# A change to a kernel

A Trainium2 kernel in Tile. Each change is traced through the code before it is run; then its result is given, and at the end why.

## The inputs

From the reference program:

~~~python
D_MODEL = 1024
BATCH = 1
SEQ = 256
DEPTH = 4
N_MIXERS = 3
BLOCK = 128
N_BUCKETS = 32
MAX_DISTANCE = 128
N_BIAS_CH = 16
DA_HEADS = 8
DA_QK_DIM = 64
DA_V_DIM = 2 * DA_QK_DIM
SB_HEADS = 16
SB_DIM = D_MODEL // SB_HEADS
SW_Q_HEADS = 16
SW_KV_HEADS = 4
SW_DIM = 64
SW_WINDOW = 128
D_FF = 2752
CONV_W = 3
EPS = 1e-6
NEG = -1e30
N_A = (DEPTH + 2) // 3
N_B = (DEPTH + 1) // 3
N_C = DEPTH // 3
DEPTH_2 = 1
D_MIX = D_MODEL
N_ATTN_HEADS = 8
ATTN_HEAD_DIM = 64
D_ATTN = N_ATTN_HEADS * ATTN_HEAD_DIM
D_POOL = D_MIX - D_ATTN
POOL_WINDOWS = (2, 4, 8, 16)
N_POOL_GROUPS = len(POOL_WINDOWS)
POOL_GROUP_DIM = D_POOL // N_POOL_GROUPS
D_IN = 3 * D_ATTN + D_POOL
MOBA_BLOCK = 256
MOBA_TOPK = 3
Q_CHUNK = 32
N_MEM = 256
XA_HEADS = 4
XA_HEAD_DIM = D_MODEL // XA_HEADS
D_FF_2 = 2816
MACARON_WEIGHT = 0.5
RMS_EPS = 1e-6
_drawn_inputs = setup_inputs
def setup_inputs(seed=0):
    out = dict(first_inputs(seed))
    for name, value in second_inputs(seed + 1).items():
        if name != "x":
            out[name + "_2"] = value
    return out
def setup_inputs(seed=0):
    import zlib
    import numpy as np
    out = dict(_drawn_inputs(seed))
    spreads = {}
    factors = {'sw_sinks': 4.658}
    for name, (base, spread) in spreads.items():
        noise = np.random.default_rng([zlib.crc32(name.encode()), seed]).standard_normal(out[name].shape)
        drawn = base * np.exp(spread * noise) if base else spread * noise
        out[name] = __import__('jax').numpy.asarray(drawn.astype(out[name].dtype))
    for name, factor in factors.items():
        out[name] = (out[name] * factor).astype(out[name].dtype)
    return out
~~~

## The kernel

This version passes the check below. Parts that the changes do not touch are left out, as marked.

~~~python
import math
from contextlib import ExitStack, contextmanager
import numpy as np
import concourse.bacc as bacc
import concourse.bass as bass
import concourse.tile as tile
from concourse import bass_utils, mybir
F32 = mybir.dt.float32
F32R = mybir.dt.float32r
AF = mybir.ActivationFunctionType
OP = mybir.AluOpType
AX = mybir.AxisListType
# ... lines 13 to 15 left out
P = 128
T = 256
D = 1024
KT = 8
DEPTH = 4
D_FF = 2752
D_FF2 = 2816
NEG = -1e30
# ... lines 24 to 30 stand in the diff
       "mem_g_2", "xa_post_g_2", "ffn2_pre_g_2", "ffn2_post_g_2"]
)
GAIN_COL = {n: KT * i for i, n in enumerate(GAINS)}
# ... lines 34 to 54 left out
        self.h, self.l, self.done, self.stacked = h, l, set(), stacked
class Net:
    def __init__(self, tc, ctx, A):
        self.tc = tc
        self.nc = tc.nc
        self.A = A
# ... lines 61 to 67 left out
        self.tmp = pool("tmp", 2)
# ... lines 69 to 71 left out
        self.rec = []
# ... lines 73 to 82 left out
        self.lo_engines = "V"
        self.lo_count = 0
        self.bt_bufs = 3
    def dma_to(self, c):
        while self.n_dma <= min(c, N_CHUNKS - 1):
            i = self.n_dma
# ... lines 89 to 95 stand in the diff
            else:
                self.nc.sync.dma_start(out=t, in_=self.A["w"][i])
            self.chunks[i] = t
            self.n_dma += 1
    def split_to(self, u):
        while self.n_split <= min(u, N_UNITS - 1):
            self.dma_to(self.n_split // 2 + 3)
            gen = self.split_next(1024, 4)
            self.spawn(gen, next(gen))
    def split_next(self, step, lag=0):
# ... lines 106 to 108 left out
        hi = self.wsp.tile([P, 1024], F32R, tag="whi", name="whi")
        lo = self.wsp.tile([P, 1024], F32R, tag="wlo", name="wlo")
        e = self.lo_engines[self.lo_count % len(self.lo_engines)]
        self.lo_count += 1
        eng = nc.gpsimd if e == "P" else nc.vector
# ... lines 114 to 122 left out
    def take(self, n=1):
        u, o = divmod(self.pos, 8)
        assert o + n <= 8
        if o <= 4 < o + n or o == 4:
            self.split_to(u + self.AHEAD)
            self.wunits.pop(u - 1, None)
        self.pos += n
        hi, lo = self.wunits[u]
        return hi[:, o * 128:(o + n) * 128], lo[:, o * 128:(o + n) * 128]
# ... lines 132 to 134 left out
    def mm(self, out, lhsT, rhs, start, stop):
        self.nc.tensor.matmul(out, lhsT, rhs, start=start, stop=stop, skip_group_check=True)
    def fm(self, specs, act, kts, first=True, last=True, rows=None):
        ah, al = act.h, act.l
        for kt in kts:
# ... lines 140 to 142 left out
            for out, name, idx, cols, clear in specs:
                hi, lo = self.wblock(name, idx, rw, cols)
# ... lines 145 to 152 left out
    def tm(self, outs, name, idx, cols, act):
        ah, al = act.h, act.l
        n = len(cols) // 128
        shared = n == 2
        for kt in range(KT):
# ... lines 158 to 160 left out
            hi, lo = self.take(n)
            for t in range(2):
                ts = slice(128 * t, 128 * t + 128)
# ... lines 164 to 167 left out
    def spawn(self, gen, delay=0):
        self.side.append([self.pos + delay, gen])
    def tick(self, force=False):
        for item in list(self.side):
            if item in self.side and (force or item[0] <= self.pos):
                try:
                    item[0] = self.pos + next(item[1])
                except StopIteration:
                    self.side.remove(item)
# ... lines 177 to 179 left out
    def ubank(self):
        return self.pu.tile([P, 512], F32, tag="u", name="u")
    def sbank(self):
        return self.psd.tile([P, 512], F32, tag="s", name="s")
# ... lines 184 to 186 left out
    def after(self, later, earlier):
# ... lines 188 to 213 left out
    def sumsq(self, j, src, n=KT, scale=None, key="ss", late=False):
# ... lines 215 to 221 left out
        sq = self.tmp.tile([P, T], F32, tag="sq", name="sq")
# ... lines 223 to 226 left out
        eng = nc.vector if j >= n - 2 else nc.gpsimd
        eng.tensor_tensor(self.acc[key], self.acc[key], sq, OP.add)
    def ones_sum(self, acc):
        ps = self.sbank()
        self.mm(ps[:, :T], self.ones, acc, True, self.late is None)
        if self.late is not None:
            self.mm(ps[:, :T], self.ones, self.late, False, True)
            self.late = None
# ... lines 235 to 241 stand in the diff
        r = self.tmp.tile([P, T], F32, tag="r", name="r")
        assert self.summed.pop(key) == KT
        self.rsqrt_of(r, self.ones_sum(self.acc[key]), 1.0 / D)
        return r
    def start_norm(self, f=None, tok=False, delay=10):
        self.r = self.rq = self.rtok = None
        def gen():
            while self.summed.get("ss") != KT:
                yield 1
            self.r = self.norm_r()
            if f is not None:
                self.rq = self.tmp.tile([P, T], F32, tag="rq", name="rq", bufs=1)
                self.nc.scalar.activation(self.rq, self.r, AF.Copy, scale=f)
            yield 8
            if tok:
                self.rtok = self.tok_r(self.r)
        self.spawn(gen(), delay)
    def tok_r(self, r):
        ps = self.sbank()
# ... lines 261 to 268 left out
    def out_proj(self, name, idx, act, rows, evac, order=tuple(range(KT)), urgent=False):
        cols = [np.arange(128 * c, 128 * c + 128) for c in range(KT)]
        banks = [self.ubank() for _ in range(3)]
# ... lines 272 to 285 left out
        for c in range(4, 6):
            evac(c, at(c))
        if urgent:
            self.order()
        for c in range(6, KT):
            evac(c, self.unit(name, idx, cols[c], act, rows=rows))
    def residual_evac(self, act, g):
        def evac(c, ps):
# ... lines 294 to 323 stand in the diff
        own = slice(64 * j, 64 * j + 64)
        if isinstance(k, tuple):
            ks, kl = k
            parts = [(q[:, j, queries], ks[:, j, keys]), (q[own, j, queries], kl[own, keys])]
        else:
            parts = [(q[own, queries], k[own, keys])]
        for n, (a, b) in enumerate(parts):
# ... lines 331 to 333 left out
    def scores(self, pool, qT, kT, khalf, bt, init):
# ... lines 335 to 337 left out
        ps = [self.sbank(), self.sbank()]
# ... lines 339 to 351 left out
        for j in range(2):
            for t in range(2):
                sl = slice(0, 128) if t == 0 else slice(128, 384)
                c = 2 * j + t
                self.exp_ln(s[:, j, sl], s[:, j, sl], AF.Exp, bias=nm[:, c:c + 1],
                                     accum_out=sm[:, c:c + 1])
# ... lines 358 to 361 left out
    def load_bias(self, pool, kind, chans):
        bt = pool.tile([P, 2, 256], F32, tag="bt", name="bt", bufs=self.bt_bufs)
        c0, c1 = chans
# ... lines 365 to 367 left out
        src = self.bt_d[kind]
        src = src[c0:c1 + 1:c1 - c0]
        self.nc.sync.dma_start(out=bt, in_=src.rearrange("h p c -> p h c"))
        return bt
    def split_from(self, act, j, src):
        nc = self.nc
        h, l = act.h, act.l
        act.done.add(j)
        nc.scalar.activation(h[:, j], src, AF.Copy)
# ... lines 377 to 387 stand in the diff
        a = pool.tile([P, 384], F32, tag="a", name="a")
        for t in range(2):
            sl = slice(0, 128) if t == 0 else slice(128, 384)
# ... lines 391 to 403 stand in the diff
        po = self.sbank()
        o = po[:, 0:T]
# ... lines 406 to 428 stand in the diff
        sh = pool.tile([P, 2, 384], F32R, tag="sh", name="sh")
        sl = pool.tile([P, 2, 384], F32R, tag="sl", name="sl")
        for j in range(2):
            ps = self.sbank()
            self.head_product(ps[:, 0:256], j, q, slice(0, 256), k, slice(0, 128), True)
            self.head_product(ps[:, 256:384], j, q, slice(128, 256), k, slice(128, 256), True)
            nc.vector.tensor_tensor(zm[:, j], ps[:, 0:384], self.sbmask, OP.add)
            nc.scalar.activation(e[:, j], zm[:, j], AF.Abs)
            self.exp_ln(e[:, j], e[:, j], AF.Exp, scale=-1.0)
            self.exp_ln(e[:, j], e[:, j], AF.Ln, bias=1.0)
# ... lines 439 to 445 stand in the diff
        for n, t in enumerate((sh, sl)):
            self.mm(c0, self.tri_r, t[:, :, 0:256], n == 0, False)
            self.mm(c0[:, :, 128:256], self.ones_r, t[:, :, 256:384], False, n == 1)
            self.mm(c1, self.tri_r, t[:, :, 256:384], n == 0, n == 1)
# ... lines 450 to 456 stand in the diff
    def pv_pair(self, oT, b, aT, vv, heads):
        v, vo = vv
        po = self.sbank()
        for j in range(2):
            vs = slice(vo + 64 * heads[j], vo + 64 * heads[j] + 64)
            hs = slice(64 * j, 64 * j + 64)
            self.mm(po[hs, 0:256], v[:, 0, vs], aT[:, j, 0:256], True, False)
            self.mm(po[hs, 128:256], v[:, 1, vs], aT[:, j, 256:384], False, True)
# ... lines 465 to 470 stand in the diff
        else:
            init = lambda j: sinks[:, 2 * j:2 * j + 1]
        s, nm, sm = self.scores(pool, q, k, None, bt, init)
        nxt(b)
        if sinks is not None:
            es = pool.tile([P, 4], F32, tag="es", name="es")
            nc.vector.tensor_tensor(es, sinks, nm, OP.add)
            self.exp_ln(es, es, AF.Exp)
            nc.vector.tensor_tensor(sm, sm, es, OP.add)
        rs = pool.tile([P, 4], F32, tag="rs", name="rs")
        nc.vector.reciprocal(rs, sm)
        for j in range(2):
# ... lines 483 to 495 stand in the diff
    def scaled(self, pool, ps, r, tag, bufs=4):
        t = pool.tile([P, T], F32, tag=tag, name=tag, bufs=bufs)
        self.scaled_ins = self.nc.vector.tensor_tensor(t, ps, r, OP.mult).ins
        return t
    def v_unit(self, vs, i, pool, name, idx, c0, xt, bufs=2):
        bank = self.ubank()
        outs = [bank[:, 0:256], bank[:, 256:512]]
        self.tm(outs, name, idx, np.arange(c0, c0 + 256), xt)
        v = pool.tile([P, 2, 256], F32, tag="v", name="v", bufs=bufs)
# ... lines 505 to 509 left out
        self.spawn(ready(), 5)
    def unit(self, name, idx, cols, act, kts=tuple(range(KT)), rows=None):
        u = self.ubank()
        self.fm([(u[:, :T], name, idx, cols, True)], act, kts, rows=rows)
        return u[:, :T]
    def units(self, name, idx, cols, act, kts=tuple(range(KT)), rows=None):
        us = [self.ubank()[:, :T] for _ in cols]
        self.fm([(u, name, idx, c, True) for u, c in zip(us, cols)], act, kts, rows=rows)
        return us
# ... lines 519 to 535 stand in the diff
                def nxt(b):
                    if b + 2 < 8:
                        self.bts[b + 2] = self.load_bias(pool, 1, SW_HEADS[b + 2])
# ... lines 539 to 545 stand in the diff
                block(0, q0)
                self.v_unit(vs, 0, pool, name, slot, D + 256, xt)
                for b in range(1, 8):
                    block(b, self.unit(name, slot, rows[b], xt))
            else:
                vget = lambda h: vs.get(h // 2) and (vs[h // 2], 128 * (h % 2))
                if layer == 0:
                    self.bts = {}
                    self.spawn(self.bias_tables(pool), 2)
                    banks = [self.ubank(), self.ubank()]
# ... lines 556 to 565 left out
                for h in range(8):
                    cols = [blk(128 * h), blk(D + 128 * h)]
                    if h == 0 and layer == 0:
                        b = self.ubank()
                        q, k = b[:, :T], b[:, T:]
                        self.fm([(q, name, slot, cols[0], True), (k, name, slot, cols[1], False)], xt, range(KT))
                        q, k = self.q_parts(pool, q), self.k_parts(pool, k)
                    elif h == 0:
                        q, k = self.units(name, slot, cols, xt)
                        q, k = self.q_parts(pool, q), self.k_parts(pool, k)
                    else:
# ... lines 577 to 585 stand in the diff
            self.out_proj("w_o", layer, oT, rows, self.residual_evac(xf, "ffn_norm%d" % layer))
        return xf
    def ffn_layer(self, layer, xf, nxt):
        nc = self.nc
        name = "ffn_w_up"
        cv = lambda i, part, tap: self.vec[:, CONV_COL + ((layer * 4 + tap) * N_UP + 2 * i + part):][:, 0:1]
        with ExitStack() as st:
            pool = st.enter_context(self.tc.tile_pool(name="ffn%d" % layer, bufs=2))
            gp = st.enter_context(self.tc.tile_pool(name="ffng%d" % layer, bufs=1))
            gh = gp.tile([P, 22, T], F32R, tag="gh", name="gh")
            gl = gp.tile([P, 21, T], F32R, tag="gl", name="gl")
            ga = Act(gh, gl, (21,))
# ... lines 598 to 604 left out
            banks = [self.ubank(), self.ubank()]
            self.fm([(b[:, p * T:p * T + T], name, layer, cols, p == 0)
                     for b, parts in zip(banks, lead) for p, cols in enumerate(parts)], xf, range(KT))
            for n, i in enumerate(order):
                parts = up_cols(i)
                np_ = len(parts)
                if n < 2:
                    bank = banks[n]
                else:
                    bank = self.ubank()
# ... lines 615 to 642 left out
            rows.append(np.tile(np.arange(128 * 21, D_FF), 2))
            self.lo_engines = "VVP"
            def after(c, ps):
                nc.vector.tensor_tensor(self.x[:, c], self.x[:, c], ps, OP.add)
                nxt(xn, c)
            self.down("ffn_w_down", layer, ga, order, after, rows)
        return xn
    def down(self, name, idx, act, order, after, rows=None):
        act.done.update(range(22))
        cols = [np.arange(128 * c, 128 * c + 128) for c in range(KT)]
        for c, u in enumerate(self.units(name, idx, cols[:2], act, order, rows)):
# ... lines 654 to 660 stand in the diff
            gp = st.enter_context(self.tc.tile_pool(name=tag + "g", bufs=1))
            gh = gp.tile([P, 22, T], F32R, tag="gh", name="gh")
            gl = gp.tile([P, 22, T], F32R, tag="gl", name="gl")
            ga = Act(gh, gl)
            self.lo_engines = "VVP"
            rget()
            names = ["%s_%s_2" % (tag, w) for w in ("w_gate", "w_up")]
            blk = lambda i: np.arange(128 * i, 128 * i + 128)
            banks = [self.ubank(), self.ubank()]
            self.fm([(banks[i][:, p * T:p * T + T], names[p], 0, blk(i), p == 0) for i in range(2) for p in range(2)],
                    xt, range(KT))
            if self.manual:
                self.order({mybir.EngineType.PE})
            for i in range(22):
                if i < 2:
                    bank = banks[i]
                else:
                    bank = self.ubank()
                    for p in range(2):
                        self.fm([(bank[:, p * T:p * T + T], names[p], 0, blk(i), True)], xt, range(KT))
                r = self.r
                u = pool.tile([P, 2, T], F32, tag="u", name="u")
                nc.vector.tensor_tensor(u, bank.rearrange("p (a t) -> p a t", t=T),
                                        r.unsqueeze(1).to_broadcast([P, 2, T]), OP.mult)
                gs = pool.tile([P, T], F32, tag="gs", name="gs")
                self.silu(gs, u[:, 0])
                g = pool.tile([P, T], F32, tag="g", name="g")
                nc.vector.tensor_tensor(g, gs, u[:, 1], OP.mult)
# ... lines 689 to 695 stand in the diff
            self.nc.scalar.activation(self.f[:, c], ps, AF.Copy, scale=gcol(c))
        return after
    def post_apply(self, act, g):
        nc = self.nc
        r = self.norm_r("post")
        yield 2
        def apply(c):
            eng = nc.gpsimd if c % 2 else nc.vector
            eng.tensor_tensor(self.f[:, c], self.f[:, c], r, OP.mult)
            nc.vector.tensor_tensor(self.x[:, c], self.x[:, c], self.f[:, c], OP.add)
        apply(0)
        for c in range(KT):
            if c + 1 < KT:
# ... lines 709 to 722 stand in the diff
            if n < 8:
                if n == 0:
                    def rmem():
                        self.rmem = self.norm_r("mem")
                        yield 6
                        self.rmtok = self.tok_r(self.rmem)
                    self.spawn(rmem(), 0)
                ps = self.unit("xa_wkv_2", 0, np.arange(128 * n, 128 * n + 128), self.mt)
                nc.vector.tensor_tensor(self.mK[:, n], ps, self.rmem, OP.mult)
            elif n % 2 == 0:
                i = (n - 8) // 2
                bank = self.ubank()
                outs = [bank[:, 0:256], bank[:, 256:512]]
                self.tm(outs, "xa_wkv_2", 0, np.arange(D + 256 * i, D + 256 * i + 256), self.mt)
                for t in range(2):
                    nc.scalar.activation(self.mV[:, t, 256 * i:256 * i + 256], outs[t], AF.Copy,
                                         scale=self.rmtok[:, t:t + 1])
    def pool_group(self, pool, oT, g, ps):
# ... lines 741 to 754 left out
        d = pool.tile([P, T], F32, tag="pd", name="pd", bufs=1)
        nc.gpsimd.tensor_tensor(d, src[:, 16:272], ic, OP.mult)
        nc.gpsimd.tensor_tensor(d, d, p[:, 16:272], OP.subtract)
        yield 18
        b = self.sbank()
        y = b[:, :T]
        self.mm(y, self.pool_w[:, g], d, True, True)
# ... lines 762 to 768 stand in the diff
        def nxt(b):
            if b + 2 < 4:
                self.bts[b + 2] = self.load_bias(pool, "alibi", (2 * b + 4, 2 * b + 5))
        for b in range(4):
            c = np.arange(128 * b, 128 * b + 128)
            if b == 0:
                self.start_norm(0.125, True)
                p, q, k = self.units("w_in_2", 0, [1536 + c, c, 512 + c], xt)
                self.spawn(self.pool_group(pool, oT, b, p))
                q = self.scaled(pool, q, self.rq, "q", 3)
                k = self.scaled(pool, k, self.r, "k", 3)
            else:
# ... lines 781 to 787 stand in the diff
        nc = self.nc
        ps = self.sbank()
        for t in range(2):
            for kt in range(2):
                self.mm(ps[:, 256 * t:256 * t + 256], q[kt][:, 128 * t:128 * t + 128], self.mK[:, 2 * h + kt],
                        kt == 0, kt == 1)
# ... lines 794 to 799 left out
        for t in range(2):
            self.exp_ln(s[:, t], ps[:, 256 * t:256 * t + 256], AF.Exp, bias=mx[:, 2 + t:3 + t],
                                 accum_out=sm[:, t:t + 1])
# ... lines 803 to 807 left out
        for kt in range(2):
# ... lines 809 to 825 left out
        self.lo_engines = "VVP"
# ... lines 827 to 832 left out
    def prelude(self, small):
        nc, A, c = self.nc, self.A, self.const
        tile_ = lambda n, s, d=F32: c.tile(s, d, name=n)
# ... lines 836 to 840 left out
        self.rv = small.tile([16, 2, 384], F32, name="rv")
# ... lines 842 to 844 left out
        self.ident = tile_("ident", [P, P])
        self.ones = tile_("ones", [P, P])
        self.ones_r = tile_("ones_r", [P, P], F32R)
        self.tri_r = tile_("tri_r", [P, P], F32R)
        self.eps = tile_("eps", [P, 1])
        self.sbmask = tile_("sbmask", [P, 384])
# ... lines 851 to 857 stand in the diff
            nc.gpsimd.dma_start(out=t, in_=A[n])
        nc.scalar.dma_start(out=self.vec[:, :CONV_COL], in_=A["vec"][:, :CONV_COL])
# ... lines 860 to 866 stand in the diff
        for _ in range(12):
            self.mm(pb[:, 384:512], self.ones, self.ones, True, True)
        self.mm(pb[:16, 0:384], self.rb, self.oh, True, True)
        xt = self.new_act()
        halves = (0 for u in range(4) for _ in self.split_next(512))
        for j in range(KT):
            self.scaled_split(xt, j, self.x[:, j], self.gain("attn_norm0", j))
# ... lines 874 to 879 stand in the diff
        return xt
    def bias_rows(self, pb):
        nc = self.nc
# ... lines 883 to 889 stand in the diff
        self.bts[0] = self.load_bias(pool, 0, (0, 1))
        yield 16
# ... lines 892 to 895 left out
    def window_rows(self):
        self.nc.vector.tensor_tensor(self.rv[:, 1], self.rv[:, 0], self.mk[:, 1], OP.add)
# ... lines 898 to 903 left out
    def small_constants(self):
        nc, A = self.nc, self.A
        nc.vector.tensor_tensor(self.lprod, self.lamt[:, :, 0], self.lamt[:, :, 1], OP.mult)
        ls = self.tmp.tile([P, 4], F32, tag="ls", name="ls", bufs=1)
        ps = self.sbank()
        self.mm(ps[:, 0:4], self.ones[:64], self.lprod, True, True)
        yield 2
        self.exp_ln(ls, ps[:, 0:4], AF.Exp)
        yield 2
        col = lambda g: self.vec[:, GAIN_COL[g]:GAIN_COL[g] + KT]
        for s in range(2):
            li = 0.8 - 0.6 * math.exp(-0.3 * (3 * s))
            nl = self.nlam[:, s:s + 1]
            nc.vector.tensor_tensor(nl, ls[:, 2 * s + 1:2 * s + 2], ls[:, 2 * s:2 * s + 1], OP.subtract)
# ... lines 918 to 925 stand in the diff
            nc.gpsimd.dma_start(out=t, in_=A[n])
        nc.gpsimd.dma_start(out=self.vec[:, CONV_COL:], in_=A["vec"][:, CONV_COL:])
        yield 20
        nc.vector.tensor_copy(self.ones_r, self.ones)
        nc.vector.tensor_copy(self.tri_r, self.tri)
        self.window_rows()
# ... lines 932 to 935 left out
        self.sumsq(j, x, scale=self.gain("final_norm", j), key="fin")
# ... lines 937 to 939 left out
    def final_r(self):
        nc = self.nc
        r = self.norm_r()
        ss = self.ones_sum(self.acc["fin"])
        t = self.tmp.tile([P, T], F32, tag="fin", name="fin", bufs=1)
# ... lines 945 to 957 left out
        self.sched.enter_context(self.tc.manual_schedule(engines=engines) if engines else self.tc.manual_schedule())
    def run(self, out):
        with self.tc.tile_pool(name="small", bufs=1) as small:
            self.order()
            xt = self.prelude(small)
# ... lines 963 to 965 left out
    def body(self, xf, out):
# ... lines 967 to 971 left out
        xt = self.ffn_layer(0, xf, nxt_of(0))
        for layer in range(1, DEPTH):
            xf = self.attn_layer(layer, xt)
            xt = self.ffn_layer(layer, xf, nxt_of(layer))
        with ExitStack() as st:
            b2 = st.enter_context(self.tc.tile_pool(name="b2", bufs=1))
            self.f = b2.tile([P, KT, T], F32, name="f")
            mp = st.enter_context(self.tc.tile_pool(name="mt", bufs=1))
            self.mt = self.new_act("mt", mp)
            def load_mem():
                for j in range(KT):
                    m = mp.tile([P, T], F32, tag="mem", name="mem", bufs=2)
                    nc.sync.dma_start(out=m, in_=self.A["memT"][:, j])
                    yield 8
                    self.scaled_split(self.mt, j, m, self.gain("mem_g_2", j))
# ... lines 987 to 993 stand in the diff
                self.mV = kv.tile([P, 2, D], F32, name="mV")
                xm = self.new_act()
                self.spawn(self.post_apply(xm, "mix_pre_g_2"), 7)
                self.mem_units(0, 8)
                self.drain()
                oT = self.new_act("o", kv)
                with self.tc.tile_pool(name="mix", bufs=2) as pool:
                    self.mix(xm, pool, oT)
# ... lines 1002 to 1004 left out
                self.spawn(self.post_apply(xx, "xa_pre_g_2"), 9)
                self.mem_units(8, 16)
                self.drain()
                oT = self.new_act("o", kv)
                with self.tc.tile_pool(name="xa", bufs=2) as pool:
                    self.xa(xx, pool, oT)
                    self.out_proj("xa_wo_2", 0, oT, None, self.post_evac(lambda c: self.gain("xa_post_g_2", c), True),
# ... lines 1012 to 1020 stand in the diff
    m = np.arange(384)
    dist = 255 - m
# ... lines 1023 to 1026 left out
    bmask = np.ascontiguousarray(np.broadcast_to(np.stack([causal, window]), (16, 2, 384)))
    i = np.arange(P)[:, None]
# ... lines 1029 to 1040 left out
def feature_major(a):
    return np.ascontiguousarray(a.reshape(T, KT, P).transpose(2, 1, 0))
def kernel(**inputs):
    inputs = {n: np.asarray(a) for n, a in inputs.items()}
    f = np.float32
    arrays = constants()
    arrays["xT"] = feature_major(inputs["x"])
# ... lines 1048 to 1053 stand in the diff
        if n[:-1] in ("attn_norm", "ffn_norm"):
            g = inputs[n[:-1]][int(n[-1])]
        else:
            g = inputs[n].reshape(D)
        vec[:, GAIN_COL[n]:GAIN_COL[n] + KT] = g.reshape(KT, P).T
    for layer in range(DEPTH):
        for i in range(22):
            for p, cols in enumerate(up_cols(i)):
# ... lines 1062 to 1064 left out
    vec[:, SUBLN_COL:SUBLN_COL + 2] = inputs["da_subln"].T
    vec[:, PSCALE_COL:PSCALE_COL + 4] = inputs["pool_scale_2"].reshape(4, P).T
    for b in range(8):
        for j in range(2):
            vec[:, SINK_COL + 4 * b + 2 * j:SINK_COL + 4 * b + 2 * j + 2] = inputs["sw_sinks"][0, SW_HEADS[b][j]]
    arrays["vec"] = vec
    nc = bacc.Bacc("TRN2", target_bir_lowering=False, num_devices=1)
    A = {}
# ... lines 1073 to 1079 stand in the diff
    w = np.zeros((N_CHUNKS, P, 2048), f)
    for n, (name, idx, rows, cols) in enumerate(net.rec):
        c, o = divmod(n, 16)
        src = inputs[name][idx]
        part = src[rows] if rows[-1] - rows[0] != 127 else src[rows[0]:rows[0] + 128]
        w[c, :, o * 128:o * 128 + 128] = part[:, cols]
# ... lines 1086 to 1090 stand in the diff
~~~

## The check

Each version is built for the chip and then run in the instruction-level simulator with its race detector on. The run must end, and the outputs must be finite and agree with the reference within bounds. A version can fail by a data race, a semaphore race, a deadlock, NaN or inf, wrong values, a read of memory that it has not written, or a refusal by the build. The simulator fills memory that was never written with NaN and refuses most reads of bytes that still belong to an earlier tile. Tile gives a tile its slot at its first write; tiles of one tag take their slots in the order in which the code first writes them, while other ready work may be reordered; a deadlock over slots is found when the kernel is built. The race detector takes semaphore waits and drains, with what follows from them, as order. Queue order serves between TensorE's matmuls and transposes, except in the row-tile case below; on another engine it does not order a compute instruction's write after an earlier compute instruction's read, whatever the distance. It also counts as data races, when nothing orders them, two engines on one PSUM bank and 32-partition quadrant, reads included; two matmuls from different row tiles of one tiling mode into one bank and quadrant; and two Pool instructions in which different Q7 cores both read or both write the same 16 partitions, the cores being counted from each operand's start partition. A wait on an engine's compute instruction covers its earlier compute instructions. Most reads of SBUF or PSUM bytes last written under another tensor's name are refused, padding included.

## Change 1, to the kernel above

~~~diff
--- before.py
+++ after.py
@@ -24,7 +24,13 @@
 EPS = 1e-6
 N_UNITS = 564
 N_CHUNKS = N_UNITS // 2
-S_DELAY = 9
+PLAN = [
+    dict(scores=14, steps=(12, 8, 1, 6, 2, 10, 1, 10, 2, 2), w_lo="VP", q_hi="A", k_hi="V", q_lo="PP", k_lo="VAA"),
+    dict(scores=15, steps=(26, 10), w_lo="VPP", q_hi="A", k_hi="A", q_lo="PP", k_lo="VVV"),
+    dict(scores=8, steps=(24, 5), w_lo="VP", q_hi="A", k_hi="A", q_lo="VV", k_lo="VAA"),
+    dict(scores=15, steps=(12, 8, 1, 6, 2, 6, 1, 6, 2, 2), w_lo="VPP", q_hi="A", k_hi="A", q_lo="VV", k_lo="VVV"),
+]
+MIX_PLAN = dict(scores=5, steps=(24, 7), w_lo="VVP")
 GAINS = (
     ["attn_norm%d" % i for i in range(DEPTH)] + ["ffn_norm%d" % i for i in range(DEPTH)]
     + ["final_norm", "ffn1_pre_g_2", "ffn1_post_g_2", "mix_pre_g_2", "mix_post_g_2", "xa_pre_g_2",
@@ -89,7 +95,8 @@
             t = self.stage.tile([P, 2048], F32, tag="stage", name="stage")
             if i == 0:
                 for q in range(4):
-                    self.nc.sync.dma_start(out=t[:, q * 512:q * 512 + 512], in_=self.A["w"][i, :, q * 512:q * 512 + 512])
+                    qs = slice(q * 512, q * 512 + 512)
+                    self.nc.sync.dma_start(out=t[:, qs], in_=self.A["w"][i, :, qs])
                     if q >= 2:
                         j = 2 * q
                         self.nc.sync.dma_start(out=self.x[:, j:j + 2], in_=self.A["xT"][:, j:j + 2])
@@ -235,7 +242,7 @@
         return ps[:, :T]
     def rsqrt_of(self, out, src, scale):
         nc = self.nc
-        ln = self.tmp.tile([P, T], F32, tag="ln", name="ln", bufs=1)
+        ln = self.tmp.tile([P, T], F32, tag="ln", name="ln", bufs=1)[:, 0:out.shape[-1]]
         self.exp_ln(ln, src, AF.Ln, scale=scale, bias=self.eps)
         self.exp_ln(out, ln, AF.Exp, scale=-0.5)
     def norm_r(self, key="ss"):
@@ -294,30 +301,38 @@
             self.nc.vector.tensor_tensor(self.x[:, c], self.x[:, c], ps, OP.add)
             self.feed(act, c, g)
         return evac
+    def copy(self, e, out, in_):
+        if e == "A":
+            self.nc.scalar.activation(out, in_, AF.Copy)
+        else:
+            self.nc.vector.tensor_copy(out, in_)
+    def subtract(self, e, out, a, b):
+        eng = self.nc.gpsimd if e == "P" else self.nc.vector
+        eng.tensor_tensor(out, a, b, OP.subtract)
     def q_parts(self, pool, ps):
-        nc = self.nc
         q = self.scaled(pool, ps, self.rq, "q", 2)
+        plan = self.plan
         qs = pool.tile([P, 2, T], F32R, tag="qs", name="qs")
         def gen():
-            nc.scalar.activation(qs, q.unsqueeze(1).to_broadcast([P, 2, T]), AF.Copy)
+            self.copy(plan["q_hi"], qs, q.unsqueeze(1).to_broadcast([P, 2, T]))
             yield 3
             for j in range(2):
                 own, other = slice(64 * j, 64 * j + 64), slice(64 - 64 * j, 128 - 64 * j)
-                nc.vector.tensor_tensor(qs[other, j], q[own], qs[own, j].bitcast(F32), OP.subtract)
+                self.subtract(plan["q_lo"][j], qs[other, j], q[own], qs[own, j].bitcast(F32))
         self.spawn(gen(), 2)
         return qs
     def k_parts(self, pool, ps, tag="", bufs=2):
-        nc = self.nc
         k = self.scaled(pool, ps, self.r, "k", 2)
+        plan = self.plan
         ks = pool.tile([P, 2, T], F32R, tag="ks" + tag, name="ks" + tag, bufs=bufs)
         kl = pool.tile([P, T], F32R, tag="kl" + tag, name="kl" + tag, bufs=bufs)
         def gen():
-            nc.scalar.activation(ks, k.unsqueeze(1).to_broadcast([P, 2, T]), AF.Copy)
+            self.copy(plan["k_hi"], ks, k.unsqueeze(1).to_broadcast([P, 2, T]))
             yield 3
-            nc.vector.tensor_tensor(kl, k, ks[:, 0].bitcast(F32), OP.subtract)
+            self.subtract(plan["k_lo"][0], kl, k, ks[:, 0].bitcast(F32))
             for j in range(2):
                 own, other = slice(64 * j, 64 * j + 64), slice(64 - 64 * j, 128 - 64 * j)
-                nc.gpsimd.tensor_copy(ks[other, j], ks[own, j])
+                self.copy(plan["k_lo"][j + 1], ks[other, j], ks[own, j])
         self.spawn(gen(), 1)
         return ks, kl
     def head_product(self, out, j, q, queries, k, keys, keys_first=False):
@@ -377,11 +392,12 @@
         nc.vector.tensor_tensor(l[:, j], src, h[:, j].bitcast(F32), OP.subtract)
     def da_head(self, pool, oT, h, slot, q, k, vget):
         nc = self.nc
+        steps = self.plan["steps"]
         bt = self.bts.pop(h)
         s, nm, sm = self.scores(pool, q, k, None, bt, lambda j: -3e38)
         if h + 2 < 8:
             self.bts[h + 2] = self.load_bias(pool, 0, (2 * h + 4, 2 * h + 5))
-        yield 12
+        yield steps[0]
         rs = pool.tile([P, 4], F32, tag="rs", name="rs")
         nc.vector.reciprocal(rs, sm)
         nc.vector.tensor_scalar(rs[:, 2:4], rs[:, 2:4], self.nlam[:, slot:slot + 1], None, op0=OP.mult)
@@ -391,13 +407,13 @@
             nc.vector.tensor_scalar(a[:, sl], s[:, 0, sl], rs[:, t:t + 1], None, op0=OP.mult)
             nc.vector.scalar_tensor_tensor(a[:, sl], s[:, 1, sl], rs[:, 2 + t:3 + t], a[:, sl],
                                            op0=OP.mult, op1=OP.add)
-        yield 8
+        yield steps[1]
         ps = self.sbank()
         self.transposed(pool, a, ps)
-        yield 1
+        yield steps[2]
         aT = pool.tile([P, 384], F32, tag="aT", name="aT")
         nc.scalar.activation(aT, ps[:, 0:384], AF.Copy)
-        yield 6
+        yield steps[3]
         while vget(h) is None:
             yield 1
         v, vo = vget(h)
@@ -406,23 +422,24 @@
         self.mm(o, v[:, 0, vo:vo + 128], aT[:, 0:256], True, False)
         self.mm(po[:, 128:256], v[:, 1, vo:vo + 128], aT[:, 256:384], False, True)
         sq = pool.tile([P, T], F32, tag="osq", name="osq")
-        yield 2
+        yield steps[4]
         nc.scalar.activation(sq, o, AF.Square)
-        yield 6
+        yield steps[5]
         ss = self.ones_sum(sq)
-        yield 1
+        yield steps[6]
         ro = pool.tile([P, T], F32, tag="ro", name="ro")
         self.rsqrt_of(ro, ss, 1.0 / 128)
-        yield 6
+        yield steps[7]
         f = pool.tile([P, T], F32, tag="of", name="of")
         nc.vector.scalar_tensor_tensor(f, o, self.subln[:, slot:slot + 1], ro, op0=OP.mult, op1=OP.mult)
-        yield 2
+        yield steps[8]
         nc.scalar.activation(oT.h[:, h], f, AF.Copy)
-        yield 2
+        yield steps[9]
         nc.vector.tensor_tensor(oT.l[:, h], f, oT.h[:, h].bitcast(F32), OP.subtract)
         oT.done.add(h)
     def sb_block(self, pool, oT, b, q, k, vget):
         nc = self.nc
+        steps = self.plan["steps"]
         zm = pool.tile([P, 2, 384], F32, tag="s", name="zm")
         e = pool.tile([P, 2, 384], F32, tag="e", name="e")
         sp = pool.tile([P, 2, 384], F32, tag="sp", name="sp")
@@ -439,7 +456,7 @@
             nc.vector.scalar_tensor_tensor(sp[:, j], zm[:, j], 0.0, e[:, j], op0=OP.max, op1=OP.add)
             nc.scalar.activation(sh[:, j], sp[:, j], AF.Copy)
             nc.vector.tensor_tensor(sl[:, j], sp[:, j], sh[:, j].bitcast(F32), OP.subtract)
-        yield 24
+        yield steps[0]
         aT = pool.tile([P, 2, 384], F32, tag="aT2", name="aT2")
         c0 = self.sbank().rearrange("p (j q) -> p j q", j=2)
         c1 = self.sbank()[:, 0:256].rearrange("p (j q) -> p j q", j=2)
@@ -450,7 +467,7 @@
         nc.vector.tensor_tensor(aT[:, :, 0:256], zm[:, :, 0:256], c0, OP.subtract)
         nc.vector.tensor_tensor(aT[:, :, 256:384], zm[:, :, 256:384], c1, OP.subtract)
         self.exp_ln(aT, aT, AF.Exp)
-        yield 10
+        yield steps[1]
         while vget(b) is None:
             yield 1
         self.pv_pair(oT, b, aT, vget(b), (0, 1))
@@ -465,6 +482,7 @@
         self.split_from(oT, b, po[:, 0:T])
     def sm_block(self, pool, oT, b, q, k, vget, sinks, nxt):
         nc = self.nc
+        steps = self.plan["steps"]
         bt = self.bts.pop(b)
         if sinks is None:
             init = lambda j: -3e38
@@ -483,13 +501,13 @@
             for t in range(2):
                 sl = slice(0, 128) if t == 0 else slice(128, 384)
                 nc.vector.tensor_scalar(s[:, j, sl], s[:, j, sl], rs[:, 2 * j + t:2 * j + t + 1], None, op0=OP.mult)
-        yield 24
+        yield steps[0]
         aT = pool.tile([P, 2, 384], F32, tag="aT2", name="aT2")
         for j in range(2):
             ps = self.sbank()
             self.transposed(pool, s[:, j], ps)
             nc.scalar.activation(aT[:, j], ps[:, 0:384], AF.Copy)
-        yield 7
+        yield steps[1]
         while vget(b) is None:
             yield 1
         self.pv_pair(oT, b, aT, vget(b), (0, 1))
@@ -519,17 +537,18 @@
     def attn_layer(self, layer, xt):
         nc = self.nc
         mixer, slot = layer % 3, layer // 3
+        self.plan = PLAN[layer]
         with ExitStack() as st:
             pool = st.enter_context(self.tc.tile_pool(name="attn%d" % layer, bufs=2))
             oT = self.new_act("o", st.enter_context(self.tc.tile_pool(name="attno%d" % layer, bufs=1)))
             name = ("da_w_qkv", "sb_w_qkv", "sw_w_qkv")[mixer]
             blk = lambda c: np.arange(c, c + 128)
-            self.start_norm(0.125, True, 34 if layer == 0 else 10)
+            self.start_norm(0.125, True, 30 if layer == 0 else 10)
             if layer == 0:
-                self.spawn(self.small_constants(), 36)
+                self.spawn(self.small_constants(), 38)
             vs = {}
             rows = None
-            self.lo_engines = "VVP"
+            self.lo_engines = self.plan["w_lo"]
             if mixer == 2:
                 self.bts = {b: self.load_bias(pool, 1, SW_HEADS[b]) for b in range(2)}
                 vget = lambda b: vs.get(0) and (vs[0], 128 * (b // 4))
@@ -539,7 +558,7 @@
                 def block(b, ps):
                     q = self.q_parts(pool, ps)
                     sk = self.vec[:, SINK_COL + 4 * b:SINK_COL + 4 * b + 4]
-                    self.spawn(self.sm_block(pool, oT, b, q, kk[b // 4], vget, sk, nxt), S_DELAY)
+                    self.spawn(self.sm_block(pool, oT, b, q, kk[b // 4], vget, sk, nxt), self.plan["scores"])
                 rows = [np.concatenate([np.arange(64 * h, 64 * h + 64) for h in SW_HEADS[b]]) for b in range(8)]
                 k0, k1, q0 = self.units(name, slot, [blk(D), blk(D + 128), rows[0]], xt)
                 kk = [self.k_parts(pool, k, str(i), 1) for i, k in enumerate((k0, k1))]
@@ -577,9 +596,9 @@
                         q = self.q_parts(pool, self.unit(name, slot, cols[0], xt))
                         k = self.k_parts(pool, self.unit(name, slot, cols[1], xt))
                     if mixer == 0:
-                        self.spawn(self.da_head(pool, oT, h, slot, q, k, vget), S_DELAY)
+                        self.spawn(self.da_head(pool, oT, h, slot, q, k, vget), self.plan["scores"])
                     else:
-                        self.spawn(self.sb_block(pool, oT, h, q, k, vget), S_DELAY)
+                        self.spawn(self.sb_block(pool, oT, h, q, k, vget), self.plan["scores"])
                     if h // 2 not in vs and h in (0, 2, 4, 7):
                         self.v_unit(vs, h // 2, pool, name, slot, 2 * D + 128 * (h // 2 * 2), xt, 3)
             xf = self.new_act()
@@ -654,7 +673,7 @@
             after(c, u)
         for c in range(2, KT):
             after(c, self.unit(name, idx, cols[c], act, order, rows))
-    def swiglu(self, tag, xt, rget, after):
+    def swiglu(self, tag, xt, rget, down):
         nc = self.nc
         with ExitStack() as st:
             pool = st.enter_context(self.tc.tile_pool(name=tag, bufs=2))
@@ -689,7 +708,7 @@
                 nc.scalar.activation(gh[:, i], g, AF.Copy)
                 nc.vector.tensor_tensor(gl[:, i], g, gh[:, i].bitcast(F32), OP.subtract)
             self.pin()
-            self.down(tag + "_w_down_2", 0, ga, range(22), after)
+            down(ga)
     def post_evac(self, gcol, late=False):
         def after(c, ps):
             self.sumsq(c, ps, key="post", late=late)
@@ -709,14 +728,70 @@
                 apply(c + 1)
             self.feed(act, c, g)
             yield 4
-    def finish(self, out):
-        nc = self.nc
-        r = self.norm_r("post")
-        for c in range(KT):
-            eng = nc.gpsimd if c % 3 == 2 else nc.vector
-            eng.tensor_tensor(self.f[:, c], self.f[:, c], r, OP.mult)
-            eng.tensor_tensor(self.x[:, c], self.x[:, c], self.f[:, c], OP.add)
-            nc.sync.dma_start(out=out[:, c], in_=self.x[:, c])
+    def token_major(self, act):
+        while len(act.done) < KT:
+            yield 1
+        yield 100
+        self.xk = self.f.rearrange("p c t -> p (c t)").rearrange("p (t d) -> p t d", t=2)
+        for t in range(2):
+            for h in range(2):
+                ps = self.sbank()
+                for c in range(4):
+                    self.nc.tensor.transpose(ps[:, 128 * c:128 * c + 128],
+                                             self.x[:, 4 * h + c, 128 * t:128 * t + 128], self.ident)
+                self.nc.scalar.activation(self.xk[:, t, 512 * h:512 * h + 512], ps, AF.Copy)
+                yield 30
+    def finish(self, act, out):
+        nc = self.nc
+        y = self.x.rearrange("p c t -> p (c t)").rearrange("p (t d) -> p t d", t=2)
+        ss = self.fp.tile([P, 2, 2], F32, tag="fss", name="fss")
+        st = self.fp.tile([P, 2], F32, tag="fst", name="fst")
+        ah, al = act.h, act.l
+        name = "ffn2_w_down_2"
+        def product(bank, t, kt, parts):
+            hi, lo = parts
+            ts = slice(128 * t, 128 * t + 128)
+            self.mm(bank, ah[:, kt, ts], hi, kt == 0, False)
+            self.mm(bank, al[:, kt, ts], hi, False, False)
+            self.mm(bank, ah[:, kt, ts], lo, False, kt == 21)
+        def evac(bank, t, h):
+            sq = self.fp.tile([P, 512], F32, tag="fsq", name="fsq")
+            nc.scalar.activation(sq, bank, AF.Square, accum_out=ss[:, t, h:h + 1])
+            if h == 1:
+                r = st[:, t:t + 1]
+                nc.vector.tensor_tensor(r, ss[:, t, 0:1], ss[:, t, 1:2], OP.add)
+                self.rsqrt_of(r, r, 1.0 / D)
+            cs = slice(512 * h, 512 * h + 512)
+            nc.vector.scalar_tensor_tensor(y[:, t, cs], bank, 0.5, self.grow[:, cs], op0=OP.mult, op1=OP.mult)
+        def last(t):
+            r = st[:, t:t + 1]
+            a, x = y[:, t], self.xk[:, t]
+            nc.scalar.activation(a[:, 0:256], a[:, 0:256], AF.Copy, scale=r)
+            nc.gpsimd.tensor_tensor(a[:, 0:256], a[:, 0:256], x[:, 0:256], OP.add)
+            for c0, c1 in ((256, 640), (640, 1024)):
+                nc.vector.scalar_tensor_tensor(a[:, c0:c1], a[:, c0:c1], r, x[:, c0:c1], op0=OP.mult, op1=OP.add)
+                nc.sync.dma_start(out=out[t, :, c0:c1], in_=a[:, c0:c1])
+            nc.scalar.dma_start(out=out[t, :, 0:256], in_=a[:, 0:256])
+        for h in range(2):
+            banks = [self.ubank() for _ in range(2)]
+            held = []
+            for kt in range(22):
+                for i in range(4):
+                    c = 512 * h + 128 * i
+                    self.rec.append((name, 0, np.arange(128 * kt, 128 * kt + 128), np.arange(c, c + 128)))
+                parts = self.take(4)
+                if h == 0 or kt < 18:
+                    for t in range(2):
+                        product(banks[t], t, kt, parts)
+                    self.tick()
+                else:
+                    held.append((kt, parts))
+            for t in range(2):
+                for kt, parts in held:
+                    product(banks[t], t, kt, parts)
+                evac(banks[t], t, h)
+                if h == 1:
+                    last(t)
     def mem_units(self, n0, n1):
         nc = self.nc
         for n in range(n0, n1):
@@ -762,7 +837,8 @@
         self.scaled_split(oT, 4 + g, y, self.vec[:, PSCALE_COL + g:PSCALE_COL + g + 1])
     def mix(self, xt, pool, oT):
         self.bt_bufs = 2
-        self.lo_engines = "VVP"
+        self.plan = MIX_PLAN
+        self.lo_engines = self.plan["w_lo"]
         self.bts = {b: self.load_bias(pool, "alibi", (2 * b, 2 * b + 1)) for b in range(2)}
         vs = {}
         vget = lambda b: vs.get(b // 2) and (vs[b // 2], 128 * (b % 2))
@@ -781,7 +857,7 @@
                 self.spawn(self.pool_group(pool, oT, b, self.unit("w_in_2", 0, 1536 + c, xt)))
                 q = self.scaled(pool, self.unit("w_in_2", 0, c, xt), self.rq, "q", 3)
                 k = self.scaled(pool, self.unit("w_in_2", 0, 512 + c, xt), self.r, "k", 3)
-            self.spawn(self.sm_block(pool, oT, b, q, k, vget, None, nxt), 5)
+            self.spawn(self.sm_block(pool, oT, b, q, k, vget, None, nxt), self.plan["scores"])
             if b % 2:
                 self.v_unit(vs, b // 2, pool, "w_in_2", 0, 1024 + 128 * (b - 1), xt, bufs=2)
     def xa_head(self, pool, oT, h, q):
@@ -851,7 +927,7 @@
         self.pool_w = tile_("pool_w", [P, 4, P])
         self.nlam = tile_("nlam", [P, 2])
         self.subln = tile_("subln", [P, 2])
-        self.ghalf = tile_("ghalf", [P, 2, KT])
+        self.ghalf = tile_("ghalf", [P, KT])
         self.gfin = tile_("gfin", [P, KT])
         for t, n in ((self.rb, "rel_bias"), (self.oh, "onehot"), (self.mk, "bmask"), (self.ident, "ident"),
                      (self.lamt, "lam")):
@@ -860,7 +936,7 @@
         for j in (0, 2):
             nc.scalar.dma_start(out=self.x[:, j:j + 2], in_=A["xT"][:, j:j + 2])
         self.pin()
-        self.dma_to(2)
+        self.dma_to(1)
         nc.vector.memset(self.ones, 1.0)
         nc.vector.memset(self.eps, EPS)
         pb = self.sbank()
@@ -874,6 +950,8 @@
             next(halves)
             if j == 1:
                 self.bias_rows(pb)
+            if j == 4:
+                self.dma_to(4)
             if j:
                 self.sumsq(j - 1, self.x[:, j - 1])
         self.sumsq(KT - 1, self.x[:, KT - 1])
@@ -883,7 +961,7 @@
         self.rows_d = self.dram.tile([2, 16, 384], F32, name="rows_d")
         self.bt_d = self.dram.tile([2, 16, P, 256], F32, name="bt_d")
         nc.vector.tensor_tensor(self.rv[:, 0], pb[:16, 0:384], self.mk[:, 0], OP.add)
-        nc.gpsimd.dma_start(out=self.rows_d[0], in_=self.rv[:, 0])
+        nc.sync.dma_start(out=self.rows_d[0], in_=self.rv[:, 0])
         self.dma_to(3)
         self.toeplitz(0, 0, 4)
     def bias_tables(self, pool):
@@ -918,8 +996,7 @@
             nc.vector.tensor_scalar(nl, nl, -li, None, op0=OP.add)
             nc.vector.tensor_scalar(self.subln[:, s:s + 1], self.vec[:, SUBLN_COL + s:SUBLN_COL + s + 1], 1.0 - li,
                                     None, op0=OP.mult)
-        for n, g in enumerate(("ffn1_post_g_2", "ffn2_post_g_2")):
-            nc.gpsimd.tensor_scalar(self.ghalf[:, n], col(g), 0.5, None, op0=OP.mult)
+        nc.gpsimd.tensor_scalar(self.ghalf, col("ffn1_post_g_2"), 0.5, None, op0=OP.mult)
         nc.vector.tensor_tensor(self.gfin, col("final_norm"), col("ffn1_pre_g_2"), OP.mult)
         yield 50
         for t, n in ((self.tri, "tri"), (self.sbmask, "sbmask"), (self.pool_w, "pool_w")):
@@ -987,7 +1064,9 @@
                     self.sumsq(j, m, key="mem")
                     yield 8
             self.spawn(load_mem(), 30)
-            self.swiglu("ffn1", xt, self.start_final, self.post_evac(lambda c: self.ghalf[:, 0, c:c + 1]))
+            self.swiglu("ffn1", xt, self.start_final,
+                        lambda g: self.down("ffn1_w_down_2", 0, g, range(22),
+                                            self.post_evac(lambda c: self.ghalf[:, c:c + 1])))
             with ExitStack() as s2:
                 kv = s2.enter_context(self.tc.tile_pool(name="kv", bufs=1))
                 self.mK = kv.tile([P, KT, T], F32, name="mK")
@@ -1012,9 +1091,11 @@
                                   urgent=True)
             xl = self.new_act()
             self.spawn(self.post_apply(xl, "ffn2_pre_g_2"))
-            self.swiglu("ffn2", xl, lambda: self.start_norm(delay=34),
-                        self.post_evac(lambda c: self.ghalf[:, 1, c:c + 1], True))
-            self.finish(out)
+            self.fp = st.enter_context(self.tc.tile_pool(name="fin", bufs=1))
+            self.grow = self.fp.tile([P, D], F32, name="grow")
+            nc.sync.dma_start(out=self.grow, in_=self.A["ffn2_post_g"].to_broadcast([P, D]))
+            self.spawn(self.token_major(xl), 20)
+            self.swiglu("ffn2", xl, lambda: self.start_norm(delay=34), lambda g: self.finish(g, out))
         assert self.pos == N_UNITS * 8, self.pos
 def constants():
     f = np.float32
@@ -1048,6 +1129,7 @@
     arrays["memT"] = feature_major(inputs["mem_2"])
     arrays["rel_bias"] = inputs["rel_bias"]
     arrays["lam"] = np.ascontiguousarray(inputs["da_lambda"].reshape(4, 2, 64).transpose(2, 0, 1))
+    arrays["ffn2_post_g"] = inputs["ffn2_post_g_2"].reshape(1, D)
     arrays["pool_w"] = np.ascontiguousarray(inputs["pool_w_2"][0].transpose(1, 0, 2))
     vec = np.zeros((P, N_VEC), f)
     for n in GAINS:
@@ -1073,7 +1155,7 @@
     for n, a in arrays.items():
         A[n] = nc.dram_tensor(n, a.shape, F32, kind="ExternalInput").ap()
     A["w"] = nc.dram_tensor("w", (N_CHUNKS, P, 2048), F32, kind="ExternalInput").ap()
-    out = nc.dram_tensor("outT", (P, KT, T), F32, kind="ExternalOutput").ap()
+    out = nc.dram_tensor("out", (2, P, D), F32, kind="ExternalOutput").ap()
     with tile.TileContext(nc) as tc, ExitStack() as ctx:
         net = Net(tc, ctx, A)
         net.run(out)
@@ -1086,5 +1168,4 @@
     arrays["w"] = w
     names = [n for n in arrays]
     r = bass_utils.run_bass_kernel_spmd(nc, [{n: arrays[n] for n in names}], core_ids=[0])
-    o = r.results[0]["outT"]
-    return np.ascontiguousarray(o.transpose(2, 1, 0).reshape(1, T, D))
+    return np.ascontiguousarray(r.results[0]["out"].reshape(1, T, D))
~~~

### Trace

1. Hunks in order.
 - `PLAN`/`MIX_PLAN`: delay and engine tables.
 - `dma_to`: only the slice is named.
 - `rsqrt_of`: `ln` is cut to the width of `out`.
 - `q_parts`/`k_parts`: engines come from the plan; `qs`, `ks`, `kl` are the buffers.
 - `da_head`, `sb_block`, `sm_block`: yields come from `steps`.
 - `attn_layer`: spawn delays 30 and 38, `scores` delays, `lo_engines`.
 - `swiglu`: takes a `down` callable.
 - `token_major`, new `finish`: `f` and `x` are reused token-major, and the last down product gives [tokens, 512] banks.
 - Prelude: `ghalf` [P, KT], `dma_to(1)`, later `dma_to(4)`.
 - `bias_rows`: the row DMA moves to the sync queue.
 - End: pool `fin`, tile `grow`, input `ffn2_post_g`, output (2, P, D).

2. Engine choices. Can Vector, Scalar and Pool write these operands? Vector writes F32R from F32 already in `nc.vector.tensor_copy(self.ones_r, self.ones)`, Scalar did so for `ks`, and Pool is an existing choice for the F32R `lo` split. All operands are in SBUF, and both inputs of each subtract start at the same partition (`q[own]`, `qs[own, j]`), so the Vector hazard of two start quadrants does not arise.

3. Pool with `q_lo="PP"`. j=0 reads partitions 0-63 and writes 64-127 at column block 0. j=1 reads 64-127 and writes 0-63 at block 1. Counted from each operand's start, cores 0-3 do all four, on disjoint bytes of `qs`. No Pool instruction in the printed code writes `q` or `qs` with another core mapping: `scaled` is Vector and the high part is Scalar. Reuse of a slot passes through the Scalar copy, which must wait for the slot's release. No overlap of bytes remains.

4. Is `qs` complete before the scores read it? The high part comes at p+2 and the low part at p+5. The shortest `scores` with parts is 8 (layer 2), the others 14 or 15. For k: p+1, then p+4. In program order the writes come first.

5. `da_head`, layer 0, yields 12, 8, 1, 6, 2, 10, 1, 10. From the scores at 0: transpose 20, `po` 27, `ss` 39, `f` 50, where it was 42. Can the longer hold on `po` starve the `s` tag? Scores of heads 0 to 4 fall at 0, 16, 32, 48, 64, so at 32 `po` plus two score banks make three; before, `po` (27 to 42) met two score banks at 32, also three. For heads 5, 6, 7, 16 apart, `po` of 5 and 6 overlap at 43 to 50 with one transient. No larger demand appears. The number of `s` banks is left out.

6. `sb_block` step 26: `sh`, `sl`, `zm` are held 26 positions, and the head two later allocates at 32 or more. Two slots suffice. `sm_block` in layer 2 keeps 24 at a period of 8, so residence of `s` is as it was.

7. Prelude. `dma_to(1)` fetches chunks 0 and 1; units 0-3, all that `halves` splits, lie in exactly these. Chunks 2 and 3 come at j=1, chunk 4 at j=4. By then five halves are emitted, so units 0 and 1 are complete and chunk 0 is free; four stages are in use. That agrees with `self.n_split // 2 + 3`, which gives 4 at n_split=2. The row DMA on sync waits for `rv`, which needs `pb`, constants and Vector work after j=1's split; those need chunk 0 and `x[:, 0:2]`, issued earlier. No cycle.

8. Early norm at 30 and constants at 38: `nlam` is emitted near 42, while head 0's use comes 12 after its scores, beyond it. `self.r` only becomes available sooner.

9. Weight positions. The new product takes 2·22·4 = 176 blocks; the old took 22·8 = 176, so the final assert holds. It starts at 4512−176 = 4336 = 542·8, so `take(4)` has o = 0 or 4. Recorded blocks go kt, then i, and `hi` spans four adjacent blocks: columns 512h to 512h+511. Consistent.

10. Held parts: h=1, kt 18-21 are units 562 and 563. No unit follows, so their slots cannot be retaken. Are they split by then, with no `tick` in kt 18-21? The last tick is at position 4496. Unit 563 is requested when u + AHEAD reaches 563; AHEAD and the yields of `split_next` are left out. With AHEAD of 3 the request is at 4484, 12 positions earlier. The printed lines do not show a failure.

11. Matmul: lhsT `ah[:, kt, ts]` is [128, 128], rhs is [128, 512] and the output fills one 2 KiB bank, which the Trainium skill gives as the limit of one output. Each bank has one `start` at kt 0, its first matmul, and one accumulation group, so no other clear reaches it. `evac` follows the last matmul of its own bank.

12. `token_major`. It waits for `len(act.done) == KT`; `apply(7)` precedes `feed(6)`, so all updates of `x` and reads of `f` are in code before the transposes and the writes of `xk`. Does it end before `finish`? The gate/up product has 22·16 = 352 positions; 100 plus four spans of 30 after the feeds fit. Element check: `x[p, c, t]` is feature 128c+p, and transposing block 4h+c lands in `xk[:, t, 512h+128c...]`. Right. Each bank's 512 columns are written by four transposes, and each overwrites, so the shared clear is harmless. Scalar reads all of them.

13. `y` is a view of `x` under the same tensor name; 8·256 = 2·1024. Its first write in `evac` comes after the transposes read `x`, a dependency on overlapping bytes that Tile tracks.

14. `finish` arithmetic. `ss` gets two partial sums, `r` their sum, then rsqrt with 1/D. `y = bank·0.5·g`, then `y·r + x`: the old `f·r + x`. `bank` is the only PSUM tensor input and `grow` is SBUF. `accum_out` writes every `ss` column before it is read. `ln[:, 0:1]` matches `r`. Pool touches only SBUF in `last`. The output ranges 0:256, 256:640, 640:1024 cover D for both t.

15. `grow`: `arrays["ffn2_post_g"]` is added before the loop that declares the dram tensors, shape (1, D). A source may repeat in a DMA. It may wait for memory freed by `kv`, whose readers need only earlier sync DMAs. Growth is about 6 KiB in the ffn2 phase only; the total cannot be formed.

16. Forecast: no failing line is found. The riskiest new access is `y` over `x` with `xk` over `f`; the loop `while len(act.done) < KT` and tracked overlaps order it. What remains open is the untick'd tail of step 10 and the space. A pass is expected.

Verdict before the run: it passes the check (chance of passing: 79 in 100).

### Result

The version passed the check.

## Why change 1 passed

A near version was refused by the build:

~~~text
ValueError: I-21738: Engine Pool is invalid for TensorScalarPtr instruction. Must be DVE. A scalar_tensor_tensor runs only on the Vector engine (DVE), and the compiler refuses the program. Use nc.vector.scalar_tensor_tensor
  line 710, in swiglu: down(ga)
  line 1092, in <lambda>: self.swiglu("ffn2", xl, lambda: self.start_norm(delay=34), lambda g: self.finish(g, out))
  line 788, in finish: last(t)
  line 766, in last: eng.scalar_tensor_tensor(y[:, t, c0:c1], y[:, t, c0:c1], r, self.xk[:, t, c0:c1],
~~~

From that version to this one:

~~~diff
--- before.py
+++ after.py
@@ -96,5 +96,6 @@
             if i == 0:
                 for q in range(4):
-                    self.nc.sync.dma_start(out=t[:, q * 512:q * 512 + 512], in_=self.A["w"][i, :, q * 512:q * 512 + 512])
+                    qs = slice(q * 512, q * 512 + 512)
+                    self.nc.sync.dma_start(out=t[:, qs], in_=self.A["w"][i, :, qs])
                     if q >= 2:
                         j = 2 * q
@@ -728,5 +729,8 @@
             self.feed(act, c, g)
             yield 4
-    def token_major(self):
+    def token_major(self, act):
+        while len(act.done) < KT:
+            yield 1
+        yield 100
         self.xk = self.f.rearrange("p c t -> p (c t)").rearrange("p (t d) -> p t d", t=2)
         for t in range(2):
@@ -762,9 +766,11 @@
         def last(t):
             r = st[:, t:t + 1]
-            for eng, c0, c1, q in ((nc.vector, 512, 832, nc.sync), (nc.gpsimd, 0, 384, nc.scalar),
-                                   (nc.vector, 832, 1024, nc.sync), (nc.vector, 384, 512, nc.sync)):
-                eng.scalar_tensor_tensor(y[:, t, c0:c1], y[:, t, c0:c1], r, self.xk[:, t, c0:c1],
-                                         op0=OP.mult, op1=OP.add)
-                q.dma_start(out=out[t, :, c0:c1], in_=y[:, t, c0:c1])
+            a, x = y[:, t], self.xk[:, t]
+            nc.scalar.activation(a[:, 0:256], a[:, 0:256], AF.Copy, scale=r)
+            nc.gpsimd.tensor_tensor(a[:, 0:256], a[:, 0:256], x[:, 0:256], OP.add)
+            for c0, c1 in ((256, 640), (640, 1024)):
+                nc.vector.scalar_tensor_tensor(a[:, c0:c1], a[:, c0:c1], r, x[:, c0:c1], op0=OP.mult, op1=OP.add)
+                nc.sync.dma_start(out=out[t, :, c0:c1], in_=a[:, c0:c1])
+            nc.scalar.dma_start(out=out[t, :, 0:256], in_=a[:, 0:256])
         for h in range(2):
             banks = [self.ubank() for _ in range(2)]
@@ -1089,5 +1095,5 @@
             self.grow = self.fp.tile([P, D], F32, name="grow")
             nc.sync.dma_start(out=self.grow, in_=self.A["ffn2_post_g"].to_broadcast([P, D]))
-            self.spawn(self.token_major(), 120)
+            self.spawn(self.token_major(xl), 20)
             self.swiglu("ffn2", xl, lambda: self.start_norm(delay=34), lambda g: self.finish(g, out))
         assert self.pos == N_UNITS * 8, self.pos
~~~

The place most likely to break is the new tail, where `y` overlays `x` and the last combine is shared among three engines. The near version ran `eng.scalar_tensor_tensor(...)` with `nc.gpsimd` as one of its engines, on columns 0 to 384. The build refused it: "Engine Pool is invalid for TensorScalarPtr instruction. Must be DVE." The rule comes from that message.

In this version columns 0 to 256 are split into two legal instructions: `nc.scalar.activation(a[:, 0:256], a[:, 0:256], AF.Copy, scale=r)` and then `nc.gpsimd.tensor_tensor(a[:, 0:256], a[:, 0:256], x[:, 0:256], OP.add)`. Both `scalar_tensor_tensor` pieces, 256 to 640 and 640 to 1024, are on `nc.vector`. The three ranges cover 1024 columns, and the value is still `y·r + x`. Pool's operands are all SBUF, so its lack of a PSUM port does not matter.

The order of reuse rests on `while len(act.done) < KT` ahead of the transposes: they are issued only after all eight chunks have been fed. The near version started `token_major` on a fixed delay of 120; its run stopped at the build, so it does not show whether that delay would have sufficed (not run).

On a chip. No chip run of this version is shown, and a pass in the simulator leaves that open.

The trace in hindsight. The forecast was right. Steps 12 to 14 decided it: the `act.done` gate, the aliases `xk` and `y`, and the legal operands. Step 14 says of Pool only that it "touches only SBUF in `last`"; that is true, but the trace did not name the instruction form, which is what the near build refused. Recounts agree: 2·22·4 = 176, 4512−176 = 4336 = 542·8, units 562 and 563 for kt 18 to 21, and `f` at 50 against 42 before. One step is false: step 5's "No larger demand appears" fails on its own timetable. With scores of heads 1, 2 and 3 at 16, 32 and 48, `po` of head 0 is held from 27 to 50 and `po` of head 1 from 43 to 66, so the two score banks at 48 make four; with `f` at 42, head 0's `po` would have ended at 42 and the count was three. The pass shows that this demand did no harm. Steps 5, 10 and 15 also rested on left-out lines (number of `s` banks, `AHEAD` and the split's yields, space); the pass settles these for the check.

To carry over. When elementwise work is moved to Pool, check the instruction form as well as its memory: `scalar_tensor_tensor` is refused there, while the plain `tensor_tensor` add on SBUF operands in this kernel builds.
